# A change to a kernel

A Trainium2 kernel in raw Bass. Each change is traced through the code before it is run; then its result is given, and at the end why.

## The inputs

From the reference program:

~~~python
D_MODEL = 2048
BATCH = 1
SEQ = 512
DEPTH = 1
N_META = 16
MIX_WIDTH = D_MODEL
RWKV_WIDTH = MIX_WIDTH // 2
RWKV_HEAD_DIM = 64
RWKV_HEADS = RWKV_WIDTH // RWKV_HEAD_DIM
RWKV_LORA_W = 64
RWKV_LORA_A = 64
RWKV_SHIFT_COLS = 3 * RWKV_WIDTH + RWKV_LORA_W + RWKV_LORA_A
RWKV_COLS = RWKV_SHIFT_COLS + RWKV_WIDTH
DIFF_WIDTH = MIX_WIDTH - RWKV_WIDTH
DIFF_HEAD_DIM = 64
DIFF_V_DIM = 2 * DIFF_HEAD_DIM
DIFF_HEADS = DIFF_WIDTH // DIFF_V_DIM
DIFF_COLS = 4 * DIFF_WIDTH
IN_COLS = RWKV_COLS + DIFF_COLS
ROPE_THETA = 10000.0
Q_BLOCK = 128
NORM_EPS = 1e-6
GN_EPS = 64e-5
SUBLN_EPS = 1e-5
kernel_name = "hymba_rwkv7_diffattn_hybrid"
_drawn_inputs = setup_inputs
def setup_inputs(seed: int = 0) -> dict:
    key = jax.random.key(seed)
    ks = jax.random.split(key, 24)
    f32 = jnp.float32
    nrm = lambda k, shape, s: jax.random.normal(k, shape, f32) * s
    H, Dh = RWKV_HEADS, RWKV_HEAD_DIM
    return {
        "x": nrm(ks[0], (BATCH, SEQ, D_MODEL), 1.0),
        "meta_tokens": nrm(ks[1], (N_META, D_MODEL), 1.0),
        "pre_norm_w": 1.0 + nrm(ks[2], (DEPTH, D_MODEL), 0.05),
        "w_in": nrm(ks[3], (DEPTH, D_MODEL, IN_COLS), D_MODEL ** -0.5),
        "rwkv_mu": jax.random.uniform(ks[4], (DEPTH, RWKV_SHIFT_COLS), f32, 0.0, 1.0),
        "rwkv_w0": jax.random.uniform(ks[5], (DEPTH, RWKV_WIDTH), f32, -3.0, 1.0),
        "rwkv_w_up": nrm(ks[6], (DEPTH, RWKV_LORA_W, RWKV_WIDTH), 0.1),
        "rwkv_a0": nrm(ks[7], (DEPTH, RWKV_WIDTH), 0.1),
        "rwkv_a_up": nrm(ks[8], (DEPTH, RWKV_LORA_A, RWKV_WIDTH), 0.1),
        "rwkv_k_k": 0.85 + nrm(ks[9], (DEPTH, RWKV_WIDTH), 0.05),
        "rwkv_k_a": 1.0 + nrm(ks[10], (DEPTH, RWKV_WIDTH), 0.05),
        "rwkv_r_k": nrm(ks[11], (DEPTH, H, Dh), 0.1),
        "rwkv_gn_w": 1.0 + nrm(ks[12], (DEPTH, RWKV_WIDTH), 0.05),
        "rwkv_gn_b": nrm(ks[13], (DEPTH, RWKV_WIDTH), 0.01),
        "diff_lam_q1": nrm(ks[14], (DEPTH, DIFF_HEAD_DIM), 0.1),
        "diff_lam_k1": nrm(ks[15], (DEPTH, DIFF_HEAD_DIM), 0.1),
        "diff_lam_q2": nrm(ks[16], (DEPTH, DIFF_HEAD_DIM), 0.1),
        "diff_lam_k2": nrm(ks[17], (DEPTH, DIFF_HEAD_DIM), 0.1),
        "diff_subln_w": 1.0 + nrm(ks[18], (DEPTH, DIFF_V_DIM), 0.05),
        "w_out": nrm(ks[19], (DEPTH, MIX_WIDTH, D_MODEL), MIX_WIDTH ** -0.5),
        "post_norm_w": 1.0 + nrm(ks[20], (DEPTH, D_MODEL), 0.05),
    }
def setup_inputs(seed=0):
    import zlib
    import numpy as np
    out = dict(_drawn_inputs(seed))
    spreads = {}
    factors = {'rwkv_k_k': 200.0,
     'rwkv_gn_b': 35.274,
     'diff_lam_q1': 200.0,
     'diff_subln_w': 9.322,
     'rwkv_a0': 4.271,
     'rwkv_k_a': 3.654,
     'rwkv_gn_w': 3.952,
     'diff_lam_q2': 3.097}
    for name, (base, spread) in spreads.items():
        noise = np.random.default_rng([zlib.crc32(name.encode()), seed]).standard_normal(out[name].shape)
        drawn = base * np.exp(spread * noise) if base else spread * noise
        out[name] = __import__('jax').numpy.asarray(drawn.astype(out[name].dtype))
    for name, factor in factors.items():
        out[name] = (out[name] * factor).astype(out[name].dtype)
    return out
~~~

## The kernel

This version passes the check below. Parts that the changes do not touch are left out, as marked.

~~~python
import math
import numpy as np
import concourse.bass as bass
from concourse import mybir
from contextlib import ExitStack
F32 = mybir.dt.float32
F32R = mybir.dt.float32r
F16 = mybir.dt.float16
ALU = mybir.AluOpType
ACT = mybir.ActivationFunctionType
AX = mybir.AxisListType.X
P = 128
D = 2048
SEQ = 512
META = 16
L = SEQ + META
KT = D // P
RW = 1024
NP_ = RW // P
HD = 64
CH = 64
PAD = CH - META
TP = PAD + L
NC = TP // CH
TG = 5
TPX = TG * P
GC = 3
NG = NC // GC
SC = NC - 1
KEPT = SC - 1
V_PAIRS = ((0, 2), (4, 6), (7,))
NV = len(V_PAIRS)
UK = 4
UPT = KT // UK
RING = 4
AHEAD = 3
AHEAD_Y = 2
LORA_COL = 3 * RW
G_COL = LORA_COL + P
ATT_COL = G_COL + RW
TILE_COLS = {"rwkv": (RW, 2 * RW, 0, G_COL),
             "attn": (ATT_COL, ATT_COL + RW, ATT_COL + 2 * RW, ATT_COL + 3 * RW)}
FIRST = {"rwkv": (0, 0, META - 2, None), "attn": (None, 0, 0, None)}
N_TILES = 1 + 4 * 2 * NP_
EDGE = 248
FIRST_HALF = META + 2 * P
WARM, WARM_TURN, WARM_LO = 20, 5, 7
EPS, GN_EPS, SUB_EPS = 1e-6, 64e-5, 1e-5
LAM0 = 0.8 - 0.6 * math.exp(0.0)
C_DECAY = math.exp(-0.5)
NEG = -3.0e38
PC = {}
_n = 0
for _name, _rows in (("mu_r", 8), ("mu_k", 8), ("mu_v", 8), ("mu_l", 1), ("w0", 8), ("a0", 8), ("k_k", 8), ("k_a", 8),
                     ("r_k", 8), ("gn_w", 8), ("gn_b", 8), ("pre", 16), ("sub", 1)):
    PC[_name] = _n
    _n += _rows
N_PAR = _n
NORM_ORDER = (4, 0, 1, 2, 3)
FILL = 3
def constants():
    i = np.arange(P)
    s, t = i[:, None], i[None, :]
    same = (s // CH) == (t // CH)
    ident = (s == t).astype(np.float32)
    col = np.arange(CH)[None, :]
    masks = np.concatenate([s % CH < col, s % CH <= col], 1).astype(np.float32)
# ... lines 68 to 70 left out
    causal = np.where(t <= s, 0.0, NEG).astype(np.float32)
    group = (s // (P // META) == t // (P // META)).astype(np.float32)
    f32 = np.concatenate([ident, group, masks, centre, block, heads, heads / HD, causal], 1).astype(np.float32)
    levels = [ident]
# ... lines 75 to 89 left out
LEVELS = 6
# ... lines 91 to 97 left out
def hybrid_layer(nc, x, meta_tokens, pre_norm_w, w_in, rwkv_mu, rwkv_w0, rwkv_w_up, rwkv_a0, rwkv_a_up,
# ... lines 99 to 101 left out
    with ctx:
        def sb(name, shape, dt=F32):
            return ctx.enter_context(nc.sbuf_tensor(name, shape, dt))
        def sem(name):
            return ctx.enter_context(nc.semaphore(name))
# ... lines 107 to 133 left out
        ARENA = 16192
        arena = sb("arena", [P, ARENA])
        taken = {}
        def carve(stage, name, n, dt=F32):
            at = taken.get(stage, 0)
            words = n if dt is F32 else n // 2
            taken[stage] = at + words
            assert taken[stage] <= ARENA, (stage, name, taken[stage])
            v = arena[:, at:at + words]
            return v if dt is F32 else v.bitcast(dt)
# ... lines 144 to 154 left out
        tmp = carve("rwkv", "tmp", TPX)
# ... lines 156 to 160 left out
        def several(count, name, n, dt=F32):
            return [carve("rwkv", f"{name}{b}", n, dt) for b in range(count)]
# ... lines 163 to 173 left out
        kp = carve("rwkv", "kp", TP)
# ... lines 175 to 182 left out
        MW = META * D // P
# ... lines 184 to 221 left out
        def c32v(name):
            at, w = C32[name]
            return c32[:, at:at + w]
        def c16v(k):
            return c16[:, k * P:(k + 1) * P]
# ... lines 227 to 231 left out
        tiles = [ctx.enter_context(nc.psum_tensor(f"tile{b}", [P, 1024], F32)) for b in range(2)]
        ma = ctx.enter_context(nc.psum_tensor("ma", [P, 1024], F32))
        mb = ctx.enter_context(nc.psum_tensor("mb", [P, 1024], F32))
        S = {}
        def s(name):
            if name not in S:
                S[name] = sem(name)
            return S[name]
        arrived = [sem(f"arrived{b}") for b in range(RING)]
        block = ctx.enter_context(nc.Block())
        INV_AT, INV_SPAN, INV_STEPS = 0.6, 21.1, 15.19
        CHAIN_FROM, CHAIN_STEP = 4.7, 1.0
        TURN_AT, LEVEL_AT, LEVEL_STEP = 2.2, 3.2, 2.0
        LATE_AT, LATE_STEP = 0.85, 0.7
        GN_AT, GN_SPREAD, GN_TURN, GN_DVE = 18.5, 7.1, 9.25, (10.25, 12.2, 14.5)
        GATE_AT = 36
        ROPE_AT = (26, 39.5)
        LORA_LAG = 4
        SQ_AT = 26
        NORM_AT, LORA_AT, KK_AT = 34.49, 36.4, 39.4
        SCAN_AT, KK_DVE, E_AT = (38.55, 39.15), 40.8, 40.9
        B_AT, K_AT = 42.4, 45.3
        PADS_AT = (46.2, 48.1, 48.9, 50.3)
        AR_AT, RKP_AT, BONUS_AT, BONUS_DVE = (52.85, 55.0), 57.1, 58.37, 59.6
        MIDDLE_AT, LAST_AT = (3.1, 3.6), (24.1, 24.6)
        TILE_AT = {"rwkv": 16.1, "attn": 15.5, None: 15.5}
        LEVEL_1 = 1.6
        MASK_AFTER = (2, 3)
        LAST_COLS = [[slice(0, D)]] * 2 + [[slice(0, D // 2), slice(D // 2, D)]] * 2
        def inv_at(g, step):
            return INV_AT + INV_SPAN * g + INV_SPAN * step / INV_STEPS
        def level_at(g, l, step):
            return inv_at(g, LEVEL_AT + LEVEL_STEP * (l - 1) + step)
        def chain_at(g, step, late, work):
            if late and work == "attn":
                return LATE_AT + LATE_STEP * step
            return inv_at((g + 1) % NG, CHAIN_FROM + CHAIN_STEP * step)
        def chunk_home(i, ch, late=0):
            return ch + GC * ((i - late) % 2) if ch >= NC - GC else ch
        def w_end_of(i, late=0):
            return w_ends[(i - late) % 2]
        def groups_so_far(i, g, late=0):
            return i * NG + (g + 1 - NG * (1 + late))
        def chunks_so_far(i, ch, late=0):
            return (i - 1 - late) * NC + ch + 1
        def states_so_far(i, ch, late=0):
            return (i - 1 - late) * SC + ch + 1
        def kept_so_far(i, ch, late=0):
            return (i - 1 - late) * KEPT + ch
        def v_turn(g, l):
            return l - 2 if g == 0 and 2 <= l < 2 + NV else None
        def rwkv_work(i, work, gn, group_norm, inverse, chain):
            gens = []
            if gn:
                gens += [chain(i, NG - 1, 1, work, gn), group_norm(i, work)]
            if work == "rwkv":
                for g in range(NG):
                    if g < NG - 1:
                        gens.append(chain(i, g, 0, work, gn))
                    gens.append(inverse(i, g))
            return gens
        def lo_places():
            spots = [inv_at(g, step) for g in range(NG) for step in (2.75, 4.55, 6.55, 8.55, 10.55, 12.55)]
            chosen = []
            for k in range(16):
                later = [p for p in spots if p >= 4 * k + 1.8 and p not in chosen]
                chosen.append(min(later, key=lambda p: abs(p - (4 * k + 4.5))) if later else 4 * k + 2.4)
            return chosen
        def gn_home(work):
            return tiles[1] if work == "rwkv" else mb
        def gn_at(work):
            return GN_AT if work == "rwkv" else 8.5
        FIRST_ATTN = NP_ + 1
        def attn_stage_at(i):
            return {FIRST_ATTN: 12, FIRST_ATTN + 1: 12.4, FIRST_ATTN + 2: 4.8}.get(i, 0)
        def attn_at(i, qi):
            return {FIRST_ATTN: 22.4, FIRST_ATTN + 1: 14.8, FIRST_ATTN + 2: 8}.get(i, 6.5) + 13 * qi
        def turn_lag(gn, qi):
            return 1.6 if gn and qi == 0 else 0
        def carried(g):
            while g[1] is not None:
                yield g[1] - KT * UK
                g[1] = next(g[0], None)
        def mixed(i):
            return ymix[:, i, :]
        def y_hi_of(k):
            return hn_hi[:, k, 0:SEQ]
        def y_lo_of(k):
            return hn_lo[:, k, 0:SEQ]
        def y_split_at(k):
            return 60.4 + 1.6 * k if k < AHEAD_Y else max(4 * k - 5.5, -1) if k < KT - 1 else 200
        def column(table, at, i):
            return table[:, at + i:at + i + 1]
        def meta_of(v):
            return v.rearrange("p (k j) t -> p j k t", j=2)[:, :, :, 0:META]
        def turn_home(j):
            return (ma, mb)[j // 2 % 2][:, j % 2 * 512:j % 2 * 512 + 2 * P]
        def turned_tokens(j):
            return j % KT, slice(META, FIRST_HALF) if j < KT else slice(FIRST_HALF, L)
        def out_banks(n):
            a, b = (tiles[0], tiles[1]) if n % 2 == 0 else (ma, mb)
            return [a[:, 0:512], a[:, 512:1024], b[:, 0:512], b[:, 512:1024]]
        def squares(act, n):
            for t in range(4):
                if t < 3 or n == 3:
                    act.wait_ge(s("rows_done"), 3 * n + t + 1)
                else:
                    act.wait_ge(s("unit_used"), UPT * N_TILES + KT * (n + 1))
                if n + t:
                    act.wait_ge(s("out_sq"), 4 * n + t)
                nc.scalar.activation(sq_junk, out_banks(n)[t], ACT.Square,
                                     accum_out=sq_sum[:, 4 * t + n:4 * t + n + 1]).then_inc(s("out_sq"), 1)
        def upto(gens, place):
            while True:
                due = [g for g in gens if g[1] is not None and g[1] <= place]
                if not due:
                    return
                g = min(due, key=lambda g: g[1])
                g[1] = next(g[0], None)
        def begin(*gens):
            return [[g, next(g, None)] for g in gens]
        def unit_of(i, k):
            return i * 16 + (UPT + k)
        class Steps:
            def __init__(self, eng, name):
                self.eng, self.sm, self.n = eng, s(name), 0
            def __call__(self, ins):
                self.n += 1
                ins.then_inc(self.sm, 1)
                self.eng.wait_ge(self.sm, self.n)
            def quiet(self, ins):
                self.n += 1
                ins.then_inc(self.sm, 1)
            def clear(self):
                if self.n:
                    self.eng.wait_ge(self.sm, self.n)
                    self.eng.sem_clear(self.sm)
                self.n = 0
        ITER = ([("rwkv", None, False), ("rwkv", "rwkv", False)] + [("rwkv", "rwkv", True)] * (NP_ - 2)
                + [("attn", "rwkv", True), ("attn", "attn", True)] + [("attn", "attn", False)] * (NP_ - 2)
                + [(None, "attn", False)])
        def iterations(body):
            for i, (proj, work, gn) in enumerate(ITER):
                body(i, proj, work, gn)
        @block.sync
        def _(sp):
            xs = x[0].rearrange("(t p) d -> p t d", p=P)
            def load_x(t):
                sp.dma_start(xin[:, t, :], xs[:, t, :]).then_inc(s(f"x_in{t}"), 16)
# ... lines 381 to 384 left out
            def load_unit(slot, col, rows0):
                src = w_in[0, rows0:rows0 + UK * P, col].rearrange("(k p) c -> p k c", p=P)
                sp.dma_start(w_raw[:, slot, :].rearrange("p (k c) -> p k c", k=UK),
                             src).then_inc(arrived[slot], 16)
            def load_lora(h):
                load_unit(h, slice(LORA_COL, LORA_COL + P), h * UK * P)
# ... lines 391 to 401 left out
            def body(i, proj, work, gn):
# ... lines 403 to 405 left out
                for k in range(16):
# ... lines 407 to 422 left out
                    if lora_next:
                        c = slice(i * P, (i + 1) * P)
                        sp.dma_start(wu[0:HD, :], rwkv_w_up[0, :, c]).then_inc(s("lora_w_in"), 16)
                        sp.dma_start(au[HD:P, :], rwkv_a_up[0, :, c]).then_inc(s("lora_w_in"), 16)
            iterations(body)
            def out_units(n, features=range(KT)):
                for k in features:
                    src = w_out[0, k * P:(k + 1) * P, n * SEQ:(n + 1) * SEQ]
                    sp.wait_ge(s("lo_done"), n * KT + (UPT * N_TILES + k - (RING - 1)))
                    sp.dma_start(w_raw[:, k % RING, :], src
                                 ).then_inc(arrived[k % RING], 16)
# ... lines 434 to 451 left out
        def _(pe):
# ... lines 453 to 466 left out
            def keep_clock(count):
                for _ in range(count):
                    mm(tiles[0][:, 512:512 + P], ident, ident, start=True, stop=True)
            def lora_part(j):
                part, k = divmod(j, KT)
                at, tok, n = ((512 - FIRST_HALF, 0, FIRST_HALF), (512, FIRST_HALF, L - FIRST_HALF))[part]
                h, c = divmod(k, UK)
                cols = slice(c * P, (c + 1) * P)
                pe.wait_ge(s("hn_lo_made"), j + 1)
                pe.wait_ge(s("lo_done"), h + 1)
                for n_, (w, t) in enumerate(((w_hi, hn_hi), (w_hi, hn_lo), (w_lo, hn_hi))):
                    last = mm(tiles[0][:, at:at + n], w[:, h, cols], t[:, k, tok:tok + n],
                              start=(k == 0 and n_ == 0), stop=(k == KT - 1 and n_ == 2))
                if part and c == UK - 1:
                    last.then_inc(s("unit_used"), 1)
            pe.wait_ge(s("ident_in"), 16)
            keep_clock(4)
            pe.wait_ge(s("norm_sq"), 1)
            mm(mb[:, 0:1], c32v("group"), norm_s[:, 4:5], start=True, stop=True).then_inc(s("meta_summed"), 1)
            keep_clock(WARM)
            pe.wait_ge(s("par_in"), 16 * 10)
# ... lines 488 to 516 left out
            def gn_pe(i, work):
# ... lines 518 to 520 left out
                if work == "rwkv":
                    pe.wait_ge(s("tile_freed"), i * 4 + 2)
                pe.wait_ge(s("s_taken"), n * SC)
                pe.wait_ge(s("y_squared"), n)
                for m in range(4):
                    last = mm(o[:, 512 + 2 * m:514 + 2 * m], t512b[:, m * P:(m + 1) * P], c32v("heads_mean"),
                              start=True, stop=True)
                last.then_inc(s("var_done"), 1)
                yield gn_at(work) + (GN_TURN if work == "rwkv" else 8)
                pe.wait_ge(s("gn_spread"), n)
                for m in range(4):
                    last = nc.tensor.transpose(o[:, 512 + m * P:512 + (m + 1) * P], t512b[:, m * P:(m + 1) * P],
                                               ident)
                last.then_inc(s("gn_turned"), 1)
            def stage_pe(i):
                n = i + 1
                o = tiles[0]
                z, a = (wu[0:HD, :], lora[0:HD, :]), (au[HD:P, :], lora[HD:P, :])
                yield NORM_AT
                pe.wait_ge(s("tile_freed"), i * 4 + 3)
                pe.wait_ge(s("sq_made"), n)
                pe.wait_ge(s("lora_made"), 1)
                pe.wait_ge(s("lora_w_in"), n * 32)
                for at, (up, down) in ((512, z), (2 * TG, a)):
                    last = mm(o[:, at:at + META], up, down[:, PAD:CH], start=True, stop=True)
                last.then_inc(s("meta_low_done"), 1)
                for m in range(TG):
                    last = mm(o[:, 2 * m:2 * m + 2], rkp[:, m * P:(m + 1) * P], c32v("heads"), start=True, stop=True)
                last.then_inc(s("n2_done"), 1)
                yield LORA_AT
                pe.wait_ge(s("meta_low_taken"), n)
                pe.wait_ge(s("n2_taken"), n)
                for at, (up, down), done in ((0, z, "z_done"), (512, a, "a_done")):
                    mm(o[:, at:at + SEQ], up, down[:, CH:TP], start=True, stop=True).then_inc(s(done), 1)
                yield KK_AT
                pe.wait_ge(s("z_tanh"), n)
                pe.wait_ge(s("a_made"), n)
                pe.wait_ge(s("kk_spread"), n)
                for m in range(TG):
                    last = nc.tensor.transpose(o[:, m * P:(m + 1) * P], emi[:, m * P:(m + 1) * P], ident)
                last.then_inc(s("kk_turned"), 1)
                yield BONUS_AT
                pe.wait_ge(s("tile_freed"), i * 4 + 4)
                pe.wait_ge(s("rkp_made"), n)
                mm(tiles[1][:, 0:SEQ], c32v("block"), rkp[:, CH:TP], start=True, stop=True).then_inc(s("bonus_done"), 1)
            def inv_pe(i, g):
                n = groups_so_far(i, g)
                cs = [g * GC + c for c in range(GC)]
                bl = lambda v, c: v[:, c * P:(c + 1) * P]
                half = lambda v, c: v[:, c * CH:(c + 1) * CH]
                single = lambda v, c: v[:, c * P:c * P + CH]
                bank = lambda k, c: ma[:, k * 512 + c * P:k * 512 + (c + 1) * P]
                def turned_x(l):
                    vg = v_turn(g, l)
                    if vg is not None:
                        pe.wait_ge(s("v_taken"), (i - 1) * NV + vg + 1)
                    for c in range(GC):
                        last = mm(bank(1, c), bl(x16, c), ident16, start=True, stop=True)
                    last.then_inc(s("xt_done"), 1)
                yield inv_at(g, 0)
# ... lines 581 to 583 left out
                for c in range(GC):
                    for h, rows in enumerate(halves):
                        last = mm(ma[:, h * 512 + c * P:h * 512 + (c + 1) * P].rearrange("p (k t) -> p k t", k=2),
                                  bk[rows, cs[c], :], ar5[rows, cs[c], :, h, :], start=True, stop=True)
                last.then_inc(s("ab_done"), 1)
                yield inv_at(g, TURN_AT)
                pe.wait_ge(s("kb_copied"), n)
                pe.wait_ge(s("first_made"), n)
                for c in range(GC):
                    last = mm(half(ma, c), bl(xt16, c), one16, start=True, stop=True)
                last.then_inc(s("t0_done"), 1)
                for c in range(GC):
# ... lines 596 to 640 left out
            def chain_pe(i, g, late, work, gn):
                b = g % 2
                n = groups_so_far(i, g, late)
                for c in range(GC):
# ... lines 645 to 658 left out
                    yo = mb[:, 512 + c * P:512 + (c + 1) * P]
                    mm(o, ar3[:, ch, 0:P], home, start=True, stop=True).then_inc(s("g_done"), 1)
                    if ch > 0:
                        mm(yo, home, ar3[:, ch, P:2 * P], start=True, stop=False)
                    yield chain_at(g, 3 * c + 1, late, work)
                    pe.wait_ge(s("g_taken"), m)
                    mm(o, t_t[b][:, c * P:(c + 1) * P], g_sb, start=True, stop=True).then_inc(s("u_done"), 1)
                    yield chain_at(g, 3 * c + 2, late, work)
                    pe.wait_ge(s("u_taken"), m)
                    pe.wait_ge(s("u_lower_taken"), m)
                    if ch < SC:
                        mm(o, bk_tok[g][:, c * P:(c + 1) * P], home, start=True,
                           stop=True).then_inc(s("s_done"), 1)
                    if ch > 0:
                        last = mm(yo, home, b_in3[g][:, c, P:2 * P], start=False, stop=True)
                        if c == GC - 1:
                            last.then_inc(s("y_done"), 1)
            def attn_stage_pe(i, gn):
                n = i - NP_
                at = attn_stage_at(i)
                yield at
                if gn:
                    pe.wait_ge(s("inv_taken"), NP_ * NG)
                else:
                    pe.wait_ge(s("o_made"), n - 1)
                pe.wait_ge(s("tile_freed"), i * 4)
                for m in range(4):
                    nc.tensor.transpose(ma[:, m * P:(m + 1) * P], xr[:, m * P:(m + 1) * P], ident)
                nc.tensor.transpose(ma[0:META, 512:512 + P], xr[:, 512:L], ident).then_inc(s("vt_turned"), 1)
            def attn_pe(i, gn):
                n = i - NP_
                for qi in range(4):
# ... lines 691 to 723 left out
                    mm(o, attn_t[:, 4 * P:5 * P], vt[:, m * P:(m + 1) * P], start=False,
                       stop=True).then_inc(s("pv_done"), 1)
                at = attn_at(i, 3)
                yield at + 14
# ... lines 728 to 731 left out
            def out_rows(n, k, t):
                bank = out_banks(n)[t]
                y = slice(t * P, (t + 1) * P)
                mm(bank, y_hi_of(k)[:, y], w_hi[:, k % RING, :], start=(k == 0), stop=False)
                mm(bank, y_hi_of(k)[:, y], w_lo[:, k % RING, :], start=False, stop=False)
                return mm(bank, y_lo_of(k)[:, y], w_hi[:, k % RING, :], start=False, stop=(k == KT - 1))
# ... lines 738 to 750 left out
            def fill(k):
                pe.wait_ge(s("o_taken"), NP_ * 4)
                pe.wait_ge(s("lo_done"), UPT * N_TILES + KT + k + 1)
                for t in (2, 3):
                    out_rows(1, k, t)
# ... lines 756 to 814 left out
        def _(act):
            A = nc.scalar.activation
            steps = Steps(act, "act_step")
            def split_hi(u, slot, turn):
                act.wait_ge(arrived[slot], turn * 16)
                if u >= RING:
                    act.wait_ge(s("unit_used"), u - (RING - 1))
                nc.scalar.copy(w_hi[:, slot, :], w_raw[:, slot, :]).then_inc(s("hi_done"), 1)
            def square_sum(t, n, cols=slice(0, D)):
                act.wait_ge(s(f"x_in{t}" if t < 4 else "meta_in"), 16)
                if n:
                    act.wait_ge(s("norm_sq"), n)
                v = xin[:, t, cols] if t < 4 else xm
                w = v.shape[-1]
                A(junk[:, 0:w], v, ACT.Square, accum_out=norm_s[:, t:t + 1]).then_inc(s("norm_sq"), 1)
# ... lines 830 to 845 left out
            for j in range(2 * KT):
                k, tokens = turned_tokens(j)
                act.wait_ge(s("x_turned"), j + 1)
                A(hn_hi[:, k, tokens], turn_home(j), ACT.Copy,
                  scale=par[:, PC["pre"] + k:PC["pre"] + k + 1]).then_inc(s("hn_hi_made"), 1)
                if j == 1:
                    split_hi(1, 1, 1)
# ... lines 853 to 856 left out
                elif j == 12:
                    act.wait_ge(s("norm_pow"), 5)
                    v = xin[:, 3, D // 2:]
                    A(v, v, ACT.Copy, scale=norm_s[:, 13:14]).then_inc(s("x_second3"), 1)
                elif j - KT in (10, 14):
                    u = UPT + (j - KT - 10) // UK
# ... lines 863 to 869 left out
            at = 512 - FIRST_HALF
            A(lora[:, PAD:TP], tiles[0][:, at:at + L], ACT.Copy, scale=om_mu[:, 24:25]).then_inc(s("lora_base"), 1)
            act.wait_ge(s("tile_freed"), 1)
            A(lora[0:HD, PAD:TP], lora[0:HD, PAD:TP], ACT.Tanh).then_inc(s("lora_made"), 1)
            def swap_halves(f):
                swap, src, w = ((q_swap, xk, SEQ), (k_swap, xv, L))[f]
                for rows in range(0, P, HD // 2):
                    other = rows ^ (HD // 2)
                    A(swap[rows:rows + HD // 2, 0:w], src[other:other + HD // 2, 0:w],
                      ACT.Copy).then_inc(s("swapped"), 1)
            def tile_act(i, proj, work, gn):
                if proj == "rwkv":
                    for q, (xt, mu) in enumerate(((xk, 8), (xv, 16), (xr, 0))):
                        yield 16 * q + TILE_AT[work]
                        act.wait_ge(s("unit_used"), i * 16 + (8 + 4 * q))
                        if work == "rwkv" and q == 1:
                            act.wait_ge(s("bonus_taken"), i)
                            act.wait_ge(s("v_turned"), i * NV)
                        elif work == "rwkv":
                            act.wait_ge(s("pads_made"), (i - 1) * NG + 1 if q == 0 else i * NG)
                        skip = FIRST[proj][q]
                        A(xt[:, PAD + skip:TP], tiles[(q + 1) % 2][:, EDGE + skip:EDGE + L], ACT.Copy,
                          scale=column(om_mu, mu, i)).then_inc(s("x_based"), 1)
                elif work == "attn":
                    for f in range(2):
                        yield 20.8 if gn and f == 0 else 16 * f + 16.3
                        act.wait_ge(s("tile_freed"), i * 4 + (f + 2))
                        act.wait_ge(s("roped"), (i - NP_) * 2 + (f - 1))
                        swap_halves(f)
                yield 63.5
                act.wait_ge(s("unit_used"), i * 16 + 20)
                A(tanh_g[:], tiles[0][:, 0:SEQ], ACT.Tanh, scale=0.5).then_inc(s("gate_tanh"), 1)
            def sq_act(i, work):
                yield SQ_AT
                act.wait_ge(s("tile_freed"), i * 4 + 2)
                if work == "rwkv":
                    act.wait_ge(s("bonus_taken"), i)
                act.wait_ge(s("zeroed"), 1)
                A(rkp[:, 0:TP], xk[:], ACT.Square, scale=column(par, PC["k_k"], i)).then_inc(s("sq_made"), 1)
            def gn_act(i, work):
                n = i - 1
                yield gn_at(work) + 2.5
                act.wait_ge(s("y_taken"), n * NG)
                act.wait_ge(s("tile_freed"), i * 4 + 1)
                A(t512b, ysum, ACT.Square).then_inc(s("y_squared"), 1)
                yield gn_at(work) + (GN_SPREAD if work == "rwkv" else 6)
                act.wait_ge(s("gn_powed"), n)
                A(t512b.rearrange("p (m d) -> p m d", d=HD), gn_pow.unsqueeze(2).broadcast_to([P, 8, HD]),
                  ACT.Copy).then_inc(s("gn_spread"), 1)
            def stage_act(i):
                n = i + 1
                yield NORM_AT + 0.9
                act.wait_ge(s("zeroed"), 1)
                if i:
                    act.wait_ge(s("pads_made"), (i - 1) * NG + 1)
                    act.wait_ge(s("rkp_made"), i)
                act.wait_ge(s("meta_low_done"), n)
                A(tmp[:, PAD:CH], tiles[0][:, 512:512 + META], ACT.Tanh, scale=0.5,
                  bias=column(half_w0, 0, i))
                act.wait_ge(s("n2_taken"), n)
                A(kp[:, PAD:CH], tiles[0][:, 2 * TG:2 * TG + META], ACT.Tanh, scale=0.5,
                  bias=column(half_a0, 0, i)).then_inc(s("meta_low_taken"), 1)
                yield LORA_AT + 0.6
                act.wait_ge(s("z_done"), n)
                A(tmp[:, CH:TP], tiles[0][:, 0:SEQ], ACT.Tanh, scale=0.5,
                  bias=column(half_w0, 0, i)).then_inc(s("z_tanh"), 1)
                act.wait_ge(s("meta_low_taken"), n)
                act.wait_ge(s("z_tanh"), n)
                A(tmp[:, PAD:TP], tmp[:, PAD:TP], ACT.Identity, scale=-0.5 * C_DECAY,
                  bias=half_decay[:]).then_inc(s("decay_made"), 1)
                act.wait_ge(s("a_done"), n)
                A(kp[:, CH:TP], tiles[0][:, 512:512 + SEQ], ACT.Tanh, scale=0.5,
                  bias=column(half_a0, 0, i)).then_inc(s("a_made"), 1)
                yield KK_AT - 0.8
                act.wait_ge(s("kk_powed"), n)
                A(emi.rearrange("p (m d) -> p m d", d=HD), kk_pow.unsqueeze(2).broadcast_to([P, 2 * TG, HD]),
                  ACT.Copy).then_inc(s("kk_spread"), 1)
                yield E_AT
                act.wait_ge(s("cum_made"), n * 2)
                act.wait_ge(s("kk_turned"), n)
                if i:
                    act.wait_ge(s("ends_made"), i)
                    act.wait_ge(s("pads_made"), i * NG)
                cum = tmp[:, 0:TP]
                A(emi[:, 0:TP], cum, ACT.Exp, scale=-1.0).then_inc(s("e_made"), 1)
                A(ew3[:, :, 1:], cum.rearrange("p (c t) -> p c t", c=NC), ACT.Exp).then_inc(s("e_made"), 1)
                yield B_AT + 0.6
                act.wait_ge(s("b_made"), n)
                A(kp[:, 0:TP], kp[:, 0:TP], ACT.Identity, scale=column(half_ka, 0, i),
                  bias=column(om_ka, 0, i)).then_inc(s("k_scaled"), 1)
                if i > 1:
                    act.wait_ge(s("s_taken"), (i - 1) * SC)
                act.wait_ge(s("e_made"), n * 2)
                A(w_end_of(n), ew3[:, :, CH], ACT.Copy).then_inc(s("ends_made"), 1)
            def gate_act(i, gn):
                yield GATE_AT
                if gn:
                    act.wait_ge(s("y_made"), i - 1)
                act.wait_ge(s("tile_freed"), i * 4 + 1)
                A(gate2[:], gate[:], ACT.Copy).then_inc(s("gate_moved"), 1)
            def inv_act(i, g):
                b = g % 2
                n = groups_so_far(i, g)
                W, H = GC * P, GC * CH
# ... lines 974 to 991 left out
                def take_xt(l):
                    act.wait_ge(s("xt_done"), n * 5 + (l - 5))
                    for rows in halves:
                        last = A(g3(xt16)[rows, :, rows], g3(ma[:, 512:512 + W])[rows, :, rows], ACT.Copy)
                    last.then_inc(s("xt_taken"), 1)
# ... lines 997 to 1019 left out
            def chain_act(i, g, late, work, gn):
                n = groups_so_far(i, g, late)
                for c in range(GC):
# ... lines 1023 to 1035 left out
                    act.wait_ge(s("u_done"), chunks_so_far(i, ch, late))
                    A(home[bottom, bottom], mb[bottom, bottom], ACT.Copy).then_inc(s("u_lower_taken"), 1)
                yield chain_at(g, 8.4, late, work)
                act.wait_ge(s("y_done"), n)
# ... lines 1040 to 1047 left out
            def attn_act(i, gn):
# ... lines 1049 to 1058 left out
                A(vt[:, 0:SEQ], ma[:, 0:SEQ], ACT.Copy).then_inc(s("vt_taken"), 1)
                A(vt[0:META, 512:512 + P], ma[0:META, 512:512 + P], ACT.Copy).then_inc(s("vt_taken"), 1)
                yield 20.9 if gn else at + 1
                if gn:
# ... lines 1063 to 1067 left out
                for qi in range(4):
# ... lines 1069 to 1080 left out
                    steps.quiet(A(attn_t[:, 0:w], ma[:, 0:w], ACT.Copy))
                    A(attn_t[0:META, 512:512 + P], ma[0:META, 512:512 + P], ACT.Copy).then_inc(s("at_taken"), 1)
                    yield base + 11.5 + turn_lag(gn, qi)
                    act.wait_ge(s("o_taken"), c)
                    A(o_sq, o_sb[:, qi * P:(qi + 1) * P], ACT.Square,
                      accum_out=at_var[:, qi:qi + 1]).then_inc(s("o_squared"), 1)
            def weights_act(i):
                for k in range(KT):
                    yield k * UK + 0.8
                    if i or k:
                        split_hi(unit_of(i, k + AHEAD), (k + AHEAD) % RING, i * 4 + (2 + (k + AHEAD) // UPT))
            def split_y_act(features):
                for k in features:
                    yield y_split_at(k)
                    act.wait_ge(s("unit_used"), UPT * N_TILES - (UPT - 1 - k // UK))
                    act.wait_ge(s("y_made" if k < NP_ else "o_made"), k % NP_ + 1)
                    A(y_hi_of(k), ymix[:, k, :], ACT.Copy).then_inc(s("y_hi"), 1)
# ... lines 1098 to 1131 left out
        def _(pool):
            T = nc.gpsimd.tensor_tensor
            def split_lo(u, slot):
                pool.wait_ge(s("hi_done"), u + 1)
                T(w_lo[:, slot, :], w_raw[:, slot, :], w_hi[:, slot, :].bitcast(F32),
                  ALU.subtract).then_inc(s("lo_done"), 1)
# ... lines 1138 to 1146 left out
            def powed(done, out_, in_, w, name, n):
                pool.wait_ge(s(done), n)
                T(out_[:, 0:w], in_[:, 0:w], power[:, 0:w], ALU.pow).then_inc(s(name), 1)
            def split_lo_behind(u, slot):
                pool.wait_ge(s("lo_done"), u)
                split_lo(u, slot)
            def norm_pool(i):
                yield NORM_AT - 1.5
                powed("n2_taken", kk_pow, kk_small, 2 * TG, "kk_powed", i + 1)
            def gn_pool(i, work):
                yield gn_at(work) + 5
                powed("var_taken", gn_pow, gn_small, 8, "gn_powed", i - 1)
            def weights_pool(i, proj, work, gn):
                for k in range(KT):
                    yield k * UK + 1.6
                    if work == "attn" and proj is not None and gn and k == 0:
                        split_lo_behind(unit_of(i, k + AHEAD), (k + AHEAD) % RING)
                    elif work != "rwkv":
                        split_lo(unit_of(i, k + AHEAD), (k + AHEAD) % RING)
            def attn_pool(i, gn):
                yield attn_at(i, 3) + 12.7
                powed("ovar_taken", at_pow, at_var, 4, "o_powed", i - NP_)
# ... lines 1169 to 1191 left out
        def _(dve):
            V = nc.vector
            steps = Steps(dve, "dve_step")
            TT, STT, TS = V.tensor_tensor, V.scalar_tensor_tensor, V.tensor_scalar
            def variance(t, total):
                TS(norm_s[:, 5 + t:6 + t], total, 1.0 / D, EPS, ALU.mult, ALU.add).then_inc(s("norm_var"), 1)
            def scaled(t, half):
                v = xin[:, t, half * (D // 2):(half + 1) * (D // 2)]
                TS(v, v, norm_s[:, 10 + t:11 + t], None, ALU.mult).then_inc(s(f"x_second{t}" if half else f"x_scaled{t}"), 1)
            def take_lo(j):
                k, tokens = turned_tokens(j)
                dve.wait_ge(s("hn_hi_made"), j + 1)
                STT(hn_lo[:, k, tokens], turn_home(j), par[:, PC["pre"] + k:PC["pre"] + k + 1],
                    hn_hi[:, k, tokens].bitcast(F32), ALU.mult, ALU.subtract).then_inc(s("hn_lo_made"), 1)
# ... lines 1206 to 1219 left out
            dve.wait_ge(s("par_turned"), 1)
            V.tensor_copy(par[:], tiles[1][:, 512:512 + N_PAR]).then_inc(s("par_made"), 1)
            dve.wait_ge(s("norm_pow"), 3)
            scaled(1, 0)
            dve.wait_ge(s("meta_turned"), 1)
            dve.wait_ge(s("par_made"), 1)
            TT(meta_scaled.rearrange("p (j k r) -> p j k r", j=2, k=P // META),
               tiles[1][:, 0:MW].rearrange("p (j r k) -> p j k r", j=2, k=P // META),
               par[:, PC["pre"]:PC["pre"] + KT].rearrange("p (k j) -> p j k", j=2).unsqueeze(3).broadcast_to(
                   [P, 2, P // META, META]), ALU.mult).then_inc(s("meta_by_pre"), 1)
            scaled(0, 1)
            scaled(1, 1)
# ... lines 1232 to 1274 left out
            STT(lora[:, PAD + 1:TP], tiles[0][:, at:at + L - 1], par[:, PC["mu_l"]:PC["mu_l"] + 1],
                lora[:, PAD + 1:TP], ALU.mult, ALU.add).then_inc(s("tile_freed"), 1)
            def tile_dve(i, proj, work, gn):
                for q in range(3):
# ... lines 1279 to 1281 left out
                    if proj == "rwkv":
                        dve.wait_ge(s("x_based"), i * 3 + (q + 1))
                        skip = FIRST[proj][q]
                        STT(xt[:, PAD + 1 + skip:TP], o[:, EDGE + skip:EDGE + L - 1], column(par, (8, 16, 0)[q], i),
                            xt[:, PAD + 1 + skip:TP], ALU.mult, ALU.add).then_inc(s("tile_freed"), 1)
                    else:
                        dve.wait_ge(s("unit_used"), i * 16 + (8 + 4 * q))
# ... lines 1289 to 1301 left out
                dve.wait_ge(s("gate_tanh"), i + 1)
                STT(gate[:], tanh_g[:], 1.0, tiles[0][:, 0:SEQ], ALU.add, ALU.mult).then_inc(s("tile_freed"), 1)
            def gn_dve(i, work):
                n = i - 1
# ... lines 1306 to 1320 left out
            def by_chunk(v):
                return v[:, 0:TP].rearrange("p (c t) -> p c t", c=NC)
            def ar_pads(cs, h):
                rows = halves[h]
                STT(ar5[rows, cs, 0, h, :], by_chunk(kk)[rows, cs], -1.0, e0[rows, cs], ALU.mult, ALU.mult)
                ins = TT(ar5[rows, cs, 1, h, :], by_chunk(xr)[rows, cs], e1[rows, cs], ALU.mult)
                if h:
                    ins.then_inc(s("pads_made"), 1)
            def stage_dve(i):
                n = i + 1
                yield NORM_AT + 0.8
                dve.wait_ge(s("n2_done"), n)
                TS(kk_small, tiles[0][:, 0:2 * TG], 1e-24, None, ALU.max).then_inc(s("n2_taken"), 1)
                for part, at in enumerate(SCAN_AT):
                    yield at
# ... lines 1336 to 1340 left out
                dve.wait_ge(s("kk_turned"), n)
                STT(kk, xk[:], column(par, PC["k_k"], i), tiles[0][:, 0:TP], ALU.mult, ALU.mult).then_inc(s("kk_made"), 1)
                yield B_AT
                dve.wait_ge(s("e_made"), n * 2)
                dve.wait_ge(s("a_made"), n)
                dve.wait_ge(s("kk_made"), n)
                STT(tmp[:, 0:TP], kp, 1.0, kk, ALU.add, ALU.mult).then_inc(s("b_made"), 1)
                yield K_AT
                dve.wait_ge(s("k_scaled"), n)
                TT(kp, kp, xk[:], ALU.mult).then_inc(s("k_made"), 1)
                yield PADS_AT[0]
                dve.wait_ge(s("k_made"), n)
# ... lines 1353 to 1371 left out
                dve.wait_ge(s("bonus_done"), n)
                TT(mixed(i), tiles[1][:, 0:SEQ], xv[:, CH:TP], ALU.mult).then_inc(s("bonus_taken"), 1)
            def lo_dve(i):
                for k, place in enumerate(lo_places()):
                    yield place
                    u, slot = unit_of(i, k + AHEAD), (k + AHEAD) % RING
                    dve.wait_ge(s("hi_done"), u + 1)
                    dve.wait_ge(s("lo_done"), u)
                    TT(w_lo[:, slot, :], w_raw[:, slot, :], w_hi[:, slot, :].bitcast(F32),
                       ALU.subtract).then_inc(s("lo_done"), 1)
# ... lines 1382 to 1400 left out
            def inv_dve(i, g):
                b = g % 2
                n = groups_so_far(i, g)
                W, H = GC * P, GC * CH
                g3 = lambda v: v.rearrange("p (c t) -> p c t", c=GC)
                at = C32["masks"][0]
                def masked(dst, rows, h):
                    src = ma[rows, h * 512:h * 512 + W].rearrange("p (c k t) -> p c k t", c=GC, k=2)
                    m = c32[rows, at:at + 2 * CH].rearrange("p (k t) -> p k t", k=2)
                    return TT(dst, src, m.unsqueeze(1).broadcast_to([HD, GC, 2, CH]), ALU.mult)
# ... lines 1411 to 1420 left out
                l4 = lv.rearrange("p (l c t) -> p l c t", l=LEVELS - 1, c=GC)
                level = lambda l, o: TT(o, g3(ab_hi), every(level_masks[:, l, :]), ALU.mult)
                level(0, g3(xt16)).then_inc(s("first_made"), 1)
                yield inv_at(g, LEVEL_1)
                level(1, l4[:, 0]).then_inc(s("level_made"), 1)
                cs = slice(g * GC, (g + 1) * GC)
                def mask_k(h):
                    other = halves[1 - h]
                    m = c32[other, at:at + 2 * CH].rearrange("p (k t) -> p k t", k=2)
                    corner = ar5[other, cs, :, h, :]
                    TT(corner, corner, m.unsqueeze(1).broadcast_to([HD, GC, 2, CH]), ALU.mult).then_inc(s("k_masked"), 1)
                for l in range(1, LEVELS):
                    yield level_at(g, l, 0.5)
                    dve.wait_ge(s("zz_done"), n * 5 + (l - 5))
                    TT(g3(z16[:, 0:H]), g3(ma[:, 0:H]), ones, ALU.add).then_inc(s("zz_taken"), 1)
                    yield level_at(g, l, 0.6)
                    if l + 1 < LEVELS:
                        level(l + 1, l4[:, l]).then_inc(s("level_made"), 1)
                    else:
                        TT(g3(ab_lo), ab32, g3(ab_hi), ALU.subtract).then_inc(s("lo_kept"), 1)
                    if l in MASK_AFTER:
                        yield level_at(g, l, 1.4)
                        dve.wait_ge(s("kb_copied"), n)
                        mask_k(MASK_AFTER.index(l))
                yield inv_at(g, 13.7)
                dve.wait_ge(s("r_done"), n)
                TT(r16.rearrange("p (c k t) -> p c k t", c=GC, k=2), g3(ma[:, 0:H]).unsqueeze(2).broadcast_to([P, GC, 2, CH]),
                   ones.unsqueeze(2).broadcast_to([P, GC, 2, CH]), ALU.add).then_inc(s("r_taken"), 1)
                yield inv_at(g, 14.7)
                dve.wait_ge(s("inv_done"), n)
                TT(g3(t_t[b]), g3(ma[:, 512:512 + W]), every(c32v("block")), ALU.mult).then_inc(s("inv_taken"), 1)
            def chain_dve(i, g, late, work, gn):
                for c in range(GC):
                    ch = g * GC + c
                    m = chunks_so_far(i, ch, late)
                    home = suv[:, chunk_home(i, ch, late), :]
                    yield chain_at(g, 3 * c + 0.3, late, work)
                    dve.wait_ge(s("g_done"), m)
                    V.tensor_copy(g_sb, mb[:, 0:P]).then_inc(s("g_taken"), 1)
                    yield chain_at(g, 3 * c + 1.3, late, work)
                    dve.wait_ge(s("u_done"), m)
                    if 0 < ch < SC:
                        dve.wait_ge(s("s_scaled"), kept_so_far(i, ch, late))
                    V.tensor_copy(home[top, top], mb[top, top]).then_inc(s("u_taken"), 1)
                    if ch < SC:
                        yield chain_at(g, 3 * c + 2.3, late, work)
# ... lines 1467 to 1469 left out
                        for rows in halves:
                            dst = suv[rows, chunk_home(i, ch + 1, late), rows]
                            src, w = mb[rows, rows], w_end_of(i, late)[rows, ch:ch + 1]
                            if ch:
                                ins = STT(dst, src, w, state0[rows, :], ALU.mult, ALU.add)
# ... lines 1475 to 1477 left out
            def rope_parts(f, n):
                src, swap, table = ((xk, q_swap, slice(META, L)), (xv, k_swap, slice(0, L)))[f]
                w = table.stop - table.start
                dve.wait_ge(s("tile_freed"), (n + NP_) * 4 + f - 2)
                if n > 1:
                    dve.wait_ge(s("roped"), n * 2 + f - 3)
                steps.quiet(TT(turned_cos[f], src[:, 0:w], cos_t[:, table], ALU.mult))
                dve.wait_ge(s("swapped"), n * 8 + 4 * f - 4)
                steps(TT(swap, swap, sin_t[:, table], ALU.mult))
            def next_rope(i):
                for f in range(2):
                    yield ROPE_AT[f]
                    rope_parts(f, i + 1 - NP_)
# ... lines 1491 to 1545 left out
            def split_y_dve(features):
                for k in features:
                    yield y_split_at(k) + 0.1
                    dve.wait_ge(s("y_hi"), k + 1)
                    TT(y_lo_of(k), ymix[:, k, :], y_hi_of(k).bitcast(F32), ALU.subtract).then_inc(s("y_lo"), 1)
# ... lines 1551 to 1575 left out
            def taken_out(n, t):
                cols = slice(n * SEQ, (n + 1) * SEQ)
                dve.wait_ge(s("out_sq"), 4 * n + t + 1)
                TT(proj_out[:, t, cols], out_banks(n)[t], post_b[:, cols], ALU.mult).then_inc(s("out_taken"), 1)
            def total(t):
                dve.wait_ge(s("out_sq"), 12 + t + 1)
                TS(sq_tot[:, t:t + 1], sq_sum[:, 4 * t + 3:4 * t + 4], 1.0 / D, sq_three[:, t:t + 1], ALU.mult,
                   ALU.add).then_inc(s("tot_made"), 1)
            def rows_out(t, part=0):
                if part == 0:
                    dve.wait_ge(s("tot_powed"), t + 1)
                    dve.wait_ge(s("out_taken"), 12 + t + 1)
                cols = LAST_COLS[t][part]
                STT(proj_out[:, t, cols], proj_out[:, t, cols], sq_tot[:, 4 + t:5 + t], x_again[t][:, cols],
                    ALU.mult, ALU.add).then_inc(s("out_made"), 1)
# ... lines 1591 to 1610 left out
INPUTS = ("x", "meta_tokens", "pre_norm_w", "w_in", "rwkv_mu", "rwkv_w0", "rwkv_w_up", "rwkv_a0", "rwkv_a_up",
          "rwkv_k_k", "rwkv_k_a", "rwkv_r_k", "rwkv_gn_w", "rwkv_gn_b", "diff_lam_q1", "diff_lam_k1",
          "diff_lam_q2", "diff_lam_k2", "diff_subln_w", "w_out", "post_norm_w")
def kernel(**inputs):
# ... lines 1615 to 1619 left out
    for name, a in [(n, inputs[n]) for n in INPUTS] + list(tables.items()):
        a = np.ascontiguousarray(a)
        arrays[name] = a
        args.append(nc.dram_tensor(name, a.shape, mybir.dt.from_np(a.dtype), kind="ExternalInput").ap())
    out = nc.dram_tensor("out", (1, SEQ, D), F32, kind="ExternalOutput").ap()
# ... lines 1625 to 1628 left out
~~~

## The check

Each version is built for the chip and then run in the instruction-level simulator with its race detector on. The run must end, and the outputs must be finite and agree with the reference within bounds. A version can fail by a data race, a semaphore race, a deadlock, NaN or inf, wrong values, a read of memory that it has not written, or a refusal by the build. The simulator fills memory that was never written with NaN and refuses most reads of bytes that still belong to an earlier tile.

## Change 1, to the kernel above

~~~diff
--- before.py
+++ after.py
@@ -43,6 +43,7 @@
 FIRST = {"rwkv": (0, 0, META - 2, None), "attn": (None, 0, 0, None)}
 N_TILES = 1 + 4 * 2 * NP_
 EDGE = 248
+META_A = 1024 - META
 FIRST_HALF = META + 2 * P
 WARM, WARM_TURN, WARM_LO = 20, 5, 7
 EPS, GN_EPS, SUB_EPS = 1e-6, 64e-5, 1e-5
@@ -539,17 +540,18 @@
                 yield NORM_AT
                 pe.wait_ge(s("tile_freed"), i * 4 + 3)
                 pe.wait_ge(s("sq_made"), n)
-                pe.wait_ge(s("lora_made"), 1)
-                pe.wait_ge(s("lora_w_in"), n * 32)
-                for at, (up, down) in ((512, z), (2 * TG, a)):
-                    last = mm(o[:, at:at + META], up, down[:, PAD:CH], start=True, stop=True)
-                last.then_inc(s("meta_low_done"), 1)
                 for m in range(TG):
                     last = mm(o[:, 2 * m:2 * m + 2], rkp[:, m * P:(m + 1) * P], c32v("heads"), start=True, stop=True)
                 last.then_inc(s("n2_done"), 1)
                 yield LORA_AT
-                pe.wait_ge(s("meta_low_taken"), n)
                 pe.wait_ge(s("n2_taken"), n)
+                pe.wait_ge(s("lora_made"), 1)
+                pe.wait_ge(s("lora_w_in"), n * 32)
+                if i:
+                    pe.wait_ge(s("meta_low_taken"), i)
+                for at, (up, down) in ((P, z), (META_A, a)):
+                    last = mm(mb[:, at:at + META], up, down[:, PAD:CH], start=True, stop=True)
+                last.then_inc(s("meta_low_done"), 1)
                 for at, (up, down), done in ((0, z, "z_done"), (512, a, "a_done")):
                     mm(o[:, at:at + SEQ], up, down[:, CH:TP], start=True, stop=True).then_inc(s(done), 1)
                 yield KK_AT
@@ -918,16 +920,15 @@
                   ACT.Copy).then_inc(s("gn_spread"), 1)
             def stage_act(i):
                 n = i + 1
-                yield NORM_AT + 0.9
+                yield LORA_AT + 0.5
                 act.wait_ge(s("zeroed"), 1)
                 if i:
                     act.wait_ge(s("pads_made"), (i - 1) * NG + 1)
                     act.wait_ge(s("rkp_made"), i)
                 act.wait_ge(s("meta_low_done"), n)
-                A(tmp[:, PAD:CH], tiles[0][:, 512:512 + META], ACT.Tanh, scale=0.5,
+                A(tmp[:, PAD:CH], mb[:, P:P + META], ACT.Tanh, scale=0.5,
                   bias=column(half_w0, 0, i))
-                act.wait_ge(s("n2_taken"), n)
-                A(kp[:, PAD:CH], tiles[0][:, 2 * TG:2 * TG + META], ACT.Tanh, scale=0.5,
+                A(kp[:, PAD:CH], mb[:, META_A:META_A + META], ACT.Tanh, scale=0.5,
                   bias=column(half_a0, 0, i)).then_inc(s("meta_low_taken"), 1)
                 yield LORA_AT + 0.6
                 act.wait_ge(s("z_done"), n)
~~~

### Trace

1. The diff by hunk.
 - Constant `META_A = 1024 - META` = 1008, the last 16 columns of a 1024-column PSUM tensor.
 - `stage_pe`: the two 16-column meta matmuls leave `tiles[0]` (columns 512:528 and 10:26) at `NORM_AT`. They are now issued after `LORA_AT` into `mb[:, 128:144]` and `mb[:, 1008:1024]`. The waits on `lora_made` and `lora_w_in` move along, the wait `meta_low_taken >= n` is dropped, and `meta_low_taken >= i` comes in for i > 0.
 - `stage_act`: the first yield goes from `NORM_AT + 0.9` to `LORA_AT + 0.5`; both Tanh reads come from `mb`; the `n2_taken` wait goes.

2. Bounds and operands. `mb` is [P, 1024] fp32, so two banks: columns 0:512 (bank 0) and 512:1024 (bank 1). 128:144 lies in bank 0 and 1008:1024 in bank 1, both in bounds. TensorE writing PSUM and ScalarE reading it are legal. Both ranges are written, with start=True, before `meta_low_done`, so the reads never see unwritten bytes.

3. Deadlock? With i=0, n=1, PE at `LORA_AT` waits for `n2_taken >= 1`. DVE gives it at `NORM_AT + 0.8` after `n2_done`, which PE increments at `NORM_AT`. ACT then meets `meta_low_done >= 1`, incremented before z and a. At i=3, PE waits `meta_low_taken >= 3`, given by iteration 2's ACT. At i=7 the count needed is 7. The printed waits form no cycle.

4. Does the dropped wait leave `tiles[0]` exposed? z overwrites bank 0, where DVE reads `tiles[0][:, 0:10]`; `n2_taken >= n` is kept in front. a overwrites bank 1, which the meta path no longer uses. ACT's `kp[:, PAD:CH]` and `tmp[:, PAD:CH]` still precede the later ops, through `meta_low_taken` and `z_tanh`. The kept waits cover this part.

5. Who else uses `mb` at this time? `chain_pe` writes g, u and s into `o`; DVE reads them as `mb[:, 0:P]`, `mb[top, top]` and `mb[rows, rows]`, all bank 0. y goes to `mb[:, 512 + c*P ...]`, columns 512:896, bank 1. Here TP=576, NC=9, NG=3. Places for group 0 are `inv_at(1, 4.7 + step)` = 28.23 + 1.389*step.
 - c=0: steps 0..2 at 28.23, 29.62, 31.01.
 - c=1: 32.40, 33.79, 35.17.
 - c=2: 36.56, 37.95, 39.34.
 `LORA_AT` = 36.4 falls between c=1's last step and c=2's first.

6. Does start=True in bank 1 wipe an open y group? The Trainium skill's PSUM page says such a matmul clears the written-bits of the whole 2 KiB bank over the quadrants written. For ch=1 the y group opens around 32.40 and is closed by `start=False, stop=True` at 35.17. For ch=2 it opens around 36.56, after the meta matmuls. TensorE matmuls complete in program order, so neither group is open at 36.4, and finished data in columns 640:768 stays. The late chain of group 2 runs from 7.13 to 18.2, far away. Accumulation is intact.

7. Is the meta write to bank 0 ordered after DVE's read of the state product? Take i=1, ch=1. PE at 35.17 issues `mm(o, bk_tok[g]..., home, ...)` with `s_done`. DVE then reads `src = mb[rows, rows]` after yield `chain_at(g, 3 * c + 2.3)` = 28.23 + 7.36 = 35.59. PE's meta matmul at 36.4 waits for:
 - `n2_taken >= 2`: DVE's TS at 34.49 + 0.8 = 35.29, earlier in DVE's stream than the 35.59 read;
 - `lora_made`, set before the loop;
 - `lora_w_in`, a DMA;
 - `meta_low_taken >= 1`, from iteration 0.
 None implies that the STT reading `mb[rows, rows]` has finished. Could another PE wait between 35.17 and 36.4 imply it? DVE's inverse step `zz_taken` for l=4 sits at `inv_at(1, 9.7)` = 35.17, also before 35.59, and the next one, l=5, at 37.95. The lo split near 36.35 feeds a unit three units ahead. The left-out lines of `inv_pe` cannot be checked, but the printed DVE increments near this place give no cover. So PE writes 128:144 of bank 0 while DVE may read 0:128 of that bank, same quadrants.

8. Is disjoint bytes enough? The PSUM page says that two engines on one bank and quadrant collide whatever the columns, reads against reads included. The earlier code bears this out: ACT waited for `n2_taken` before reading `tiles[0][:, 10:26]`, although DVE's read was only of columns 0:10, with no shared byte.

9. Is ACT's meta read of bank 0 ordered against the chain? ACT reads `mb[:, P:P + META]` at place 36.9. PE's next g matmul, `mm(o, ar3[:, ch, 0:P], home, ...)`, is at 36.56 and the u matmul at 37.95. No PE wait for `meta_low_taken >= n` remains in `stage_pe`. `u_lower_taken`, from ACT and so after its 36.9 read, is awaited only at 39.34. The g matmul depends on the state taken by DVE. DVE's `V.tensor_copy(g_sb, mb[:, 0:P])` at 36.97 waits only on `g_done`, so it can also read bank 0 beside ACT. Some waits in `chain_pe` (lines 645 to 658) are left out; none printed closes this.

10. Bank 1: ACT's read of 1008:1024 is also unordered with PE's y matmul for ch=2, `mm(yo, home, ...)` into 768:896 at about 36.56. It is the same kind of conflict. Iteration 0 has no chain, so there the new location is free; the trouble begins at i=1 and repeats through i=7.

11. Weighing. Values would be right if the accesses happened to stay apart, since columns and accumulation groups are disjoint. The missing orders come first: meta write against DVE's state read, then ACT's meta read against the g matmul and the g copy, all in one bank and quadrant. The forecast is a PSUM bank conflict reported as a data race. The remaining doubt is a transitive wait in the left-out lines.

Verdict before the run: it fails with a data race (chance of passing: 14 in 100).

### Result

The version failed with a data race.

~~~text
PsumBankConflict: PSUM bank conflict (core 0): DVE READ(mb) and the earlier PE WRITE(mb) both use PSUM bank 6, partitions 0-31, and nothing orders them: the earlier instruction is PE instruction #913 and engine DVE is only synchronized with PE instructions through #900.
Prior Instruction I-1894 :  PE Matmult wait:S[meta_low_taken]>=1 out=[dt.float32@mb_set+128:[[1024, 128], [1, 16]]] in=[dt.float32@lora_set+48:[[640, 64], [1, 16]], dt.float32@arena_set+1040:[[16192, 64], [1, 128]]] start_tensor_calc=True stop_tensor_calc=True tile_size=(64, 128) tile_position=(0, 0) 
Current Instruction I-15368 : DVE TensorScalarPtr wait:S[s_done]>=2 out=[dt.float32@arena_set+6783:[[16192, 64], [1, 64]]] in=[dt.float32@mb_set:[[1024, 64], [1, 64]], dt.float32@arena_set+1763:[[16192, 64], [1, 1]], dt.float32@arena_set+12287:[[16192, 64], [1, 64]]] op0=AluOpType.mult reverse0=False op1=AluOpType.add reverse1=False apply_transpose=False is_tensor_scalar_addr=False is_scalar_tensor_tensor=True is_tensor_tensor_scan=False negate_second_output=False 
~~~

## Trying a fix

Step 7 found it: PE #913 is the `mb+128` meta write, DVE's read is the state product (`s_done>=2`), covered only through #900. The meta write needs `s_taken` first; steps 9 and 10 need `meta_low_taken` before chunk 2, without delaying z or a.

~~~diff
--- before.py
+++ after.py
@@ -549,5 +549,5 @@
                 pe.wait_ge(s("lora_w_in"), n * 32)
                 if i:
-                    pe.wait_ge(s("meta_low_taken"), i)
+                    pe.wait_ge(s("s_taken"), states_so_far(i, 1))
                 for at, (up, down) in ((P, z), (META_A, a)):
                     last = mm(mb[:, at:at + META], up, down[:, PAD:CH], start=True, stop=True)
@@ -555,4 +555,6 @@
                 for at, (up, down), done in ((0, z, "z_done"), (512, a, "a_done")):
                     mm(o[:, at:at + SEQ], up, down[:, CH:TP], start=True, stop=True).then_inc(s(done), 1)
+                yield LORA_AT + 0.1
+                pe.wait_ge(s("meta_low_taken"), n)
                 yield KK_AT
                 pe.wait_ge(s("z_tanh"), n)
@@ -921,5 +923,5 @@
             def stage_act(i):
                 n = i + 1
-                yield LORA_AT + 0.5
+                yield LORA_AT + 0.05
                 act.wait_ge(s("zeroed"), 1)
                 if i:
~~~

`s_taken` at (i-1)*8+2 puts the meta writes behind chunk 1's state reads. ACT reads at 36.45, and PE waits at 36.5, before chunk 2's g matmul at 36.56; the end-of-iteration order also replaces the removed wait for `i`. z and a still issue first. The places keep producer before consumer, so no cycle shows. The remaining risks are the left-out `s_taken` increment, likely one per state, and left-out readers of `mb`. Chance of passing: 85 in 100.

The patched version passed the check.

The run confirms that the patched version passes the simulator check; it was not run on a chip. The patch cures the fault and keeps the meta products in `mb`. It orders more than change 1 did: z and a, behind the meta matmuls in PE's queue, now also follow the `s_taken` wait, and later PE work follows ACT's meta reads. What replaces the removed wait for `i` is no order at the end of an iteration: it is the new wait `meta_low_taken >= n` at place 36.5 of the iteration before, where n equals this iteration's `i`. The `meta_low_taken` wait and the moved yield were not tested alone.

## Why change 1 failed

The deciding rule is in the Trainium skill's PSUM page: two engines may not use one bank and quadrant unordered, whatever the columns. Before the change the meta products lay in `tiles[0]`, off the chain's banks, where the `meta_low_taken` and `n2_taken` waits ordered the neighbours. A chip would be harmed when the accesses overlap: that page says the hardware raises `PSUM_COLLISION` and colliding reads mostly return wrong data.

The trace in hindsight. The forecast was right. Step 7 decided it, and step 8 supplied the bank rule. One slip: step 9 puts the g copy "at 36.97"; 28.2286 + 6.3 * 1.38907 is 36.98, which changes nothing. Step 7 left open a transitive wait in unseen `inv_pe` lines, and step 11 kept that doubt; the message settles it for this pair. The further conflicts of steps 9 and 10, ACT's meta reads against the chain, were not shown by a run of their own and rest partly on left-out `chain_pe` lines. The patched version orders PE's chunk 2 matmuls after those reads.

To carry over. When a matmul output moves into spare columns of a PSUM tensor that another pipeline uses, list every other engine's access to that bank and quadrant around the new place, and find a wait, direct or through another engine, that orders each one. Disjoint columns give no order, and a semaphore that counts only the previous iteration's accesses does not order this iteration's.
